# A change to a kernel

A Trainium2 kernel in Tile. Each change is traced through the code before it is run; then its result is given, and at the end why.

## The inputs

From the reference program:

~~~python
D_MODEL = 2048
BATCH = 1
SEQ = 256
DEPTH = 1
HEAD_DIM = 128
MLA_HEADS = D_MODEL // (2 * HEAD_DIM)
MOBA_HEADS = D_MODEL // (2 * HEAD_DIM)
MLA_NOPE = 128
MLA_ROPE = 64
MLA_V = 128
KV_RANK = 512
MOBA_BLOCK = 256
MOBA_TOPK = 3
Q_CHUNK = 128
MOBA_Q_CHUNK = 64
PLE_DIM = 256
ROPE_THETA = 10000.0
EPS = 1e-6
NEG = -1e30
D_FF = -(-8 * D_MODEL // (3 * 256)) * 256
MLA_Q_COLS = MLA_HEADS * (MLA_NOPE + MLA_ROPE)
MOBA_W = MOBA_HEADS * HEAD_DIM
MLA_OUT = MLA_HEADS * MLA_V
MIX_WIDTH = MLA_OUT + MOBA_W
IN_COLS = MLA_Q_COLS + KV_RANK + MLA_ROPE + 3 * MOBA_W
kernel_name = "hybrid_mla_moba_parallel_heads"
_drawn_inputs = setup_inputs
def setup_inputs(seed: int = 0) -> dict:
    key = jax.random.key(seed)
    ks = jax.random.split(key, 20)
    f32 = jnp.float32
    def w(k, shape, fan_in):
        return jax.random.normal(k, shape, f32) * (fan_in ** -0.5)
    def gain(k, shape):
        return 1.0 + 0.02 * jax.random.normal(k, shape, f32)
    x = jax.random.normal(ks[0], (BATCH, SEQ, D_MODEL), f32)
    p = jax.random.normal(ks[1], (DEPTH, BATCH, SEQ, PLE_DIM), f32)
    positions = jnp.broadcast_to(jnp.arange(SEQ, dtype=jnp.int32)[None, :], (BATCH, SEQ))
    return {
        "x": x,
        "p": p,
        "positions": positions,
        "attn_norm": gain(ks[2], (DEPTH, D_MODEL)),
        "w_in": w(ks[3], (DEPTH, D_MODEL, IN_COLS), D_MODEL),
        "kv_norm": gain(ks[4], (DEPTH, KV_RANK)),
        "w_ukv": w(ks[5], (DEPTH, KV_RANK, MLA_HEADS * (MLA_NOPE + MLA_V)), KV_RANK),
        "w_o": w(ks[6], (DEPTH, MIX_WIDTH, D_MODEL), MIX_WIDTH),
        "ffn_norm": gain(ks[7], (DEPTH, D_MODEL)),
        "w_gate": w(ks[8], (DEPTH, D_MODEL, D_FF), D_MODEL),
        "w_up": w(ks[9], (DEPTH, D_MODEL, D_FF), D_MODEL),
        "w_down": w(ks[10], (DEPTH, D_FF, D_MODEL), D_FF),
        "ple_norm": gain(ks[11], (DEPTH, D_MODEL)),
        "w_ple_gate": w(ks[12], (DEPTH, D_MODEL, D_MODEL), D_MODEL),
        "w_ple_proj": w(ks[13], (DEPTH, PLE_DIM, D_MODEL), PLE_DIM),
        "final_norm": gain(ks[14], (D_MODEL,)),
    }
def setup_inputs(seed=0):
    import zlib
    import numpy as np
    out = dict(_drawn_inputs(seed))
    spreads = {}
    factors = {'attn_norm': 8.0, 'kv_norm': 8.0, 'ffn_norm': 4.21, 'ple_norm': 8.0, 'final_norm': 2.786}
    for name, (base, spread) in spreads.items():
        noise = np.random.default_rng([zlib.crc32(name.encode()), seed]).standard_normal(out[name].shape)
        drawn = base * np.exp(spread * noise) if base else spread * noise
        out[name] = __import__('jax').numpy.asarray(drawn.astype(out[name].dtype))
    for name, factor in factors.items():
        out[name] = (out[name] * factor).astype(out[name].dtype)
    return out
~~~

## The kernel

This version passes the check below. Parts that the changes do not touch are left out, as marked.

~~~python
from contextlib import ExitStack
import concourse.bass as bass
import concourse.tile as tile
from concourse import mybir
from concourse._compat import with_exitstack
F32 = mybir.dt.float32
F32R = mybir.dt.float32r
BF = mybir.dt.bfloat16
I32 = mybir.dt.int32
AF = mybir.ActivationFunctionType
ALU = mybir.AluOpType
AX = mybir.AxisListType
PSUM = bass.MemoryType.PSUM
SEQ, D = 256, 2048
NT = SEQ // 128
KD = D // 128
HM, HB = 8, 8
NOPE, ROPE, DH = 128, 64, 128
RANK, PLE, DFF = 512, 256, 5632
C_KV = HM * (NOPE + ROPE)
C_PE = C_KV + RANK
C_QB = C_PE + ROPE
C_KB = C_QB + HB * DH
C_VB = C_KB + HB * DH
EPS = 1e-6
NEG = -1e30
MAGIC = 12582912.0
TWO_PI = 6.283185307179586
@with_exitstack
def kernel_body(ctx, tc, x, p, positions, attn_norm, w_in, kv_norm, w_ukv, w_o, ffn_norm,
                             w_gate, w_up, w_down, ple_norm, w_ple_gate, w_ple_proj, final_norm,
                             inv_freq, out):
    nc = tc.nc
    ctx.enter_context(tc.manual_schedule())
    const = ctx.enter_context(tc.tile_pool(name="const", bufs=1))
    wpool = ctx.enter_context(tc.tile_pool(name="wpool", bufs=3))
    big = ctx.enter_context(tc.tile_pool(name="big", bufs=1))
    work = ctx.enter_context(tc.tile_pool(name="work", bufs=2))
    small = ctx.enter_context(tc.tile_pool(name="small", bufs=2))
    psum = ctx.enter_context(tc.tile_pool(name="psum", bufs=1, space=PSUM))
    bank = [psum.tile([128, 512], F32, name=f"bank{i}") for i in range(8)]
    B = {"acc": bank[0:4], "rot": bank[4:8], "next": 0}
    def obank():
        b = B["rot"][B["next"] % len(B["rot"])]
        B["next"] += 1
        return b
    def swap_banks():
        n, rot = B["next"] % len(B["rot"]), B["rot"]
        B["acc"], B["rot"], B["next"] = rot[n:] + rot[:n], B["acc"], 0
    aT = [big.tile([128, KD, SEQ], F32R, name=f"aT{i}") for i in range(2)]
    xt = big.tile([128, NT, D], F32, name="x", tag="xh")
    x_v = x.rearrange("b (t q) d -> q (b t) d", q=128)
    def load_x(dst, c0, c1):
        nc.sync.dma_start(dst[:, :, c0:c1], x_v[:, :, c0:c1])
    jp = const.tile([128, 128], I32, name="jp")
    nc.gpsimd.iota(jp, pattern=[[1, 128]], base=0, channel_multiplier=-1)
    tabs = big.tile([128, 1152], F32, name="tabs", tag="tabs")
    cos, sin = (tabs[:, i:i + 128].rearrange("q (t f) -> q t f", t=NT) for i in (0, 128))
    kpeT, mask, inv, growa, growb = tabs[:, 256:512], tabs[:, 512:896], tabs[:, 896:960], tabs[0:16, 1024:1152], tabs[0:36, 1024:1152]
    nc.sync.dma_start(growa, attn_norm.rearrange("o (k q) -> (o k) q", q=128))
    load_x(xt, 0, 256)
    posi = const.tile([128, NT], I32, name="posi")
    def load_small():
        nc.gpsimd.tensor_copy(inv[:, 0:1], xt[:, 0, 256:257])
        nc.gpsimd.dma_start(inv, bass.AP(tensor=inv_freq.tensor, offset=inv_freq.offset, ap=[[0, 128], [1, 64]]))
        nc.gpsimd.dma_start(posi, positions.rearrange("o (t q) -> q (o t)", q=128))
        for g, r0, n in ((kv_norm, 0, 4), (ffn_norm, 4, 16), (ple_norm, 20, 16)):
            nc.gpsimd.dma_start(growb[r0:r0 + n], g.rearrange("o (k q) -> (o k) q", q=128))
    warm = const.tile([128, 1], F32, name="warm0")
    nc.vector.memset(warm, 0.0)
    nc.scalar.copy(warm, warm)
    ident = const.tile([128, 128], F32, name="ident")
    nc.vector.tensor_scalar(ident, jp, 0.0, None, op0=ALU.is_equal)
    nc.vector.memset(mask[:, 128:256], 0.0)
    nc.vector.tensor_scalar(mask[:, 0:128], jp, 0.0, NEG, op0=ALU.is_gt, op1=ALU.mult)
    nc.vector.tensor_scalar(mask[:, 256:384], jp, 0.0, NEG, op0=ALU.is_gt, op1=ALU.mult)
    gain = const.tile([128, 52], F32, name="gain")
    def gains(rows, c0):
        n = rows.shape[0]
        b = obank()
        nc.tensor.transpose(b[:, 0:n], rows, ident[:n, :n])
        nc.vector.tensor_copy(gain[:, c0:c0 + n], b[:, 0:n])
    zero = work.tile([128, 512], BF, name="junk", tag="junk")
    nc.vector.memset(zero, 0.0)
    def warm_up(n):
        wb = obank()
        for _ in range(n):
            nc.tensor.matmul(wb, zero[:, 0:128], zero, start=True, stop=True)
    warm_up(4)
    gains(growa, 0)
    G_ATT, G_KV, G_FFN, G_PLE = 0, 16, 20, 36
    def split_psum(hi, lo, ps, scale=None):
        if scale is None:
            nc.scalar.copy(hi, ps)
            nc.vector.tensor_tensor(lo, ps, hi.bitcast(F32), op=ALU.subtract)
        else:
            nc.scalar.mul(hi, ps, scale)
            nc.vector.scalar_tensor_tensor(lo, ps, scale, hi.bitcast(F32), op0=ALU.mult, op1=ALU.subtract)
    def act_transpose(src, k0, g0, dst, kd0=None, scaled=False, sums=None):
        kd0 = k0 if kd0 is None else kd0
        part = src[:, :, k0 * 128:k0 * 128 + 256]
        if scaled:
            part = S["nrm"][:, (k0 // 2) % 2]
        b = obank()
        for i in range(2):
# ... lines 106 to 108 left out
        if sums is None:
            for i in range(2):
                split_psum(dst[0][:, kd0 + i, :], dst[1][:, kd0 + i, :], b[:, i * 256:(i + 1) * 256],
                           gain[:, g0 + k0 + i:g0 + k0 + i + 1])
            return
        whole, some = S["nrm"][:, 2], S["nrm"][:, 3]
        for i in range(2):
            nc.scalar.mul(whole[:, i], b[:, i * 256:(i + 1) * 256], gain[:, g0 + k0 + i:g0 + k0 + i + 1])
        split_psum(dst[0][:, kd0:kd0 + 2, :], dst[1][:, kd0:kd0 + 2, :], whole)
        a11, a21, a12, a22 = (whole[:, i, t * 128:(t + 1) * 128] for i in range(2) for t in range(2))
        some = some.rearrange("q a (b c) -> q (a b) c", b=2)[:, 0:3]
# ... lines 120 to 125 left out
    def square_sum(src, acc):
        junk = work.tile([128, 512], BF, name="junk", tag="junk")
        nc.scalar.activation(junk[:, :src.shape[-1]], src, AF.Square, accum_out=acc)
    def make_rstd(ss, n, name):
        nt = ss.shape[1]
        v = small.tile([128, nt], F32, name="rs_v", tag="rs_v")
        nc.vector.tensor_reduce(v, ss, axis=AX.X, op=ALU.add)
        nc.vector.tensor_scalar(v, v, 1.0 / n, EPS, op0=ALU.mult, op1=ALU.add)
        s = small.tile([128, nt], F32, name="rs_s", tag="rs_s")
        nc.scalar.activation(s, v, AF.Sqrt)
        y = small.tile([128, nt], F32, name="rs_y", tag="rs_y")
        nc.vector.reciprocal(y, s)
        e = small.tile([128, nt], F32, name="rs_e", tag="rs_e")
# ... lines 139 to 141 left out
        r = const.tile([128, nt], F32, name=name)
        nc.vector.tensor_tensor(r, y, e, op=ALU.mult)
        return r
    units = []
    class Unit:
        pass
    def group(name, srcs, ks, chunks, lhs, evac, pool=None, singles=0, per=2, sums=None, sevens=(), adding=(),
              order=None, swap=False, bank0=0, deep=False):
        pairs = [ks[i:i + 1] for i in range(singles)] + [ks[i:i + per] for i in range(singles, len(ks), per)]
        st = {"banks": None, "begun": set()}
        for i, pr in enumerate(pairs):
            u = Unit()
            u.name, u.srcs, u.ks, u.chunks, u.lhs, u.st = name, srcs, pr, chunks, lhs, st
            u.first, u.last, u.evac, u.pool = i == 0, i == len(pairs) - 1, evac, pool
            u.order = order or [(c, t) for c in range(len(chunks)) for t in range(NT)]
            u.idx, u.store, u.again = i, None, None
            u.strassen, u.sevens_first, u.sevens_end = i in sevens, i in sevens[:1], i in sevens[-1:]
            u.mixed, u.sums, u.swap, u.bank0, u.deep, u.adding = len(sevens) > 0, sums, swap, bank0, deep, i in adding
            units.append(u)
    raw = {}
    RING = 12
    raws = [wpool.tile([128, 2048], F32, name=f"raw{i}", tag=f"raw{i}", bufs=1) for i in range(3)]
    ring = [wpool.tile([128, RING * 512], F32R, name=f"ring{p}", tag=f"ring{p}", bufs=1) for p in "hl"]
    more = []
    asking = [-1]
    def load(i):
        if i >= len(units) or units[i].again or i in raw:
            return
        u = units[i]
        u.asked = asking[0]
        n = sum(c1 - c0 for _, c0, c1 in u.srcs)
        nk = len(u.ks)
        if u.raw >= len(raws):
            raws.append(big.tile([128, 2048], F32, name=f"raw{u.raw}", tag=f"f1{'hl'[u.raw - 3]}"))
        r = raws[u.raw][:, 0:nk * n].rearrange("q (k c) -> q k c", k=nk)
        o = 0
        for w, c0, c1 in u.srcs:
            k0 = u.ks[0]
            nc.sync.dma_start(r[:, :, o:o + c1 - c0],
                              w[k0 * 128:(k0 + nk) * 128, c0:c1].rearrange("(k q) c -> q k c", q=128))
            o += c1 - c0
        raw[i] = r
    class Job:
        pass
    jobs, turns = [], []
    def plan(wide):
        last, at = {}, 0
        def job(i, kind, kks, places):
            nonlocal at
            u, jb = units[i], Job()
            jb.unit, jb.kind, jb.kks, jb.turn, jb.first = i, kind, kks, len(turns), None
            if u.store:
                jb.wait = len(turns) - 3
            else:
                top = RING + 4 if u.deep else RING
                while at >= top or (at < RING < at + places) or at + places > top:
                    at = 0 if at + 1 >= top else at + 1
                jb.first = at
                jb.wait = max(last.get(x, -1) for x in range(at, at + places))
                for x in range(at, at + places):
                    last[x] = len(turns)
                at += places
            jobs.append(jb)
            return jb
        order = [0, 1, 2]
        for i, u in enumerate(units):
            u.turns = []
            if u.again:
                continue
            if i == wide + 3:
                order = [3, 4] + order
            u.raw = order.pop(0)
            order.append(u.raw)
            nch, nk = len(u.chunks), len(u.ks)
            if u.strassen:
                todo = [[("11 22", (0,), 2)], [("21", (0,), 1)], [("t3 t1", (0,), 2)], [("t2 t4", (0,), 2)]]
            elif u.store or u.adding or not u.mixed:
                todo = [[("", tuple(range(nk)), nk * nch)]]
            else:
                todo = [[("", (kk,), nch)] for kk in range(nk)]
                if u.last:
                    todo = [[x for y in todo for x in y]]
            for t in todo:
                u.turns.append([job(i, *x) for x in t])
                turns.append(i)
    def parts_of(jb):
        u = units[jb.unit]
        if not hasattr(jb, "h"):
            c = sum(b - a for _, a, b in u.srcs)
            n = {"": c * len(jb.kks), "21": 512}.get(jb.kind, 1024)
            if jb.first is None:
                hl = [x.rearrange("q k c -> q (k c)") for x in parts_tile("wf", u.store, (len(jb.kks), c))]
            elif jb.first >= RING:
                if not more:
                    more.extend(big.tile([128, 2048], F32R, name=f"more{p}", tag=f"f2{p}") for p in "hl")
                o = (jb.first - RING) * 512
                hl = [x[:, o:o + n] for x in more]
            else:
                hl = [x[:, jb.first * 512:jb.first * 512 + n] for x in ring]
            jb.h, jb.l = hl
            for j, kk in enumerate(jb.kks if not jb.kind else ()):
                u.parts = getattr(u, "parts", {})
                u.parts[kk] = [x[:, j * c:j * c + c] for x in hl]
        return jb.h, jb.l
    def raw_of(jb):
        f = raw[jb.unit].rearrange("q k c -> q (k c)")
        c = f.shape[1] // len(units[jb.unit].ks)
        c0, c1 = {"11 22": (512, 1536), "21": (1536, 2048), "t3 t1": (0, 1024), "t2 t4": (1024, 2048),
                  "": (jb.kks[0] * c, (jb.kks[-1] + 1) * c)}[jb.kind]
        return f[:, c0:c1]
    def by_row_tile(n, *aps):
        return [x.rearrange("q (k c) -> q k c", k=n) for x in aps]
    def split_hi(jb, c0=0, c1=None, n=1):
        h, l, r = by_row_tile(n, *parts_of(jb), raw_of(jb))
        if units[jb.unit].adding:
            nc.scalar.mul(l, r, -1.0)
            nc.gpsimd.dma_start(l, r, accum_op=ALU.add)
        nc.scalar.copy(h[:, :, c0:c1], r[:, :, c0:c1])
    def split_lo(jb, c0=0, c1=None, n=1):
        if units[jb.unit].adding:
            return
        h, l, r = by_row_tile(n, *parts_of(jb), raw_of(jb))
        tt = nc.vector.tensor_tensor
        tt(l[:, :, c0:c1], r[:, :, c0:c1], h[:, :, c0:c1].bitcast(F32), op=ALU.subtract)
        if jb.kind in ("11 22", "21"):
            f = raw[jb.unit].rearrange("q k c -> q (k c)")
            b12, b11, b22, b21 = (f[:, 512 * j:512 * j + 512] for j in range(4))
            if jb.kind == "11 22":
                tt(b11, b12, b11, op=ALU.subtract)
                tt(b12, b12, b22, op=ALU.subtract)
                tt(b22, b22, b11, op=ALU.subtract)
            else:
                tt(b21, b21, b22, op=ALU.subtract)
    def split(jb):
        split_hi(jb)
        split_lo(jb)
    def three(b, xs, h, l, start, stop):
        xh, xl = xs
        nc.tensor.matmul(b, xh, h, start=start, stop=False)
        nc.tensor.matmul(b, xl, h, start=False, stop=False)
        nc.tensor.matmul(b, xh, l, start=False, stop=stop)
    def take_banks(u):
        banks = u.st["banks"] = u.st["banks"] or {}
        for j, ct in enumerate(u.order):
            if ct not in banks:
                banks[ct] = B["acc"][(j + u.bank0) % 4] if u.pool is None else obank()
    def begins(u, key):
        new = key not in u.st["begun"]
        u.st["begun"].add(key)
        return new
    def product(u, kks):
        end = u.last and kks[-1] == len(u.ks) - 1
        take_banks(u)
        parts = u.parts if not u.again else units[u.again].parts
        for c, t in u.order:
            c0, c1 = u.chunks[c]
            b = u.st["banks"][c, t][:, 0:c1 - c0]
            for kk in kks:
                h, l = parts[kk]
                three(b, u.lhs(u.ks[kk], t), h[:, c0:c1], l[:, c0:c1], begins(u, (c, t)), end and kk == kks[-1])
            if end:
                if u.mixed and u.evac is not gate_add:
                    us = S["U"][:, t, c0:c1]
                    nc.vector.tensor_tensor(us, us, b, op=ALU.add)
                    u.evac(c, t, c0, c1, us)
                else:
                    u.evac(c, t, c0, c1, b)
        if end and u.mixed:
            B["acc"], B["rot"], B["next"] = u.st["free"], [u.st["banks"][ct] for ct in u.order], 0
        elif end and u.swap:
            swap_banks()
    def seven(u, turn):
        st = u.st
        if turn == 0 and u.sevens_first:
            take_banks(u)
            n = B["next"] % 4
            st["free"] = B["rot"][n:] + B["rot"][:n]
            B["rot"], B["next"] = [st["banks"][0, 1]] if u.first else [], 0
            st.update(zip(("m1", "m7", "m5", "m6"), st["free"]))
        h, l = u.turns[turn][0].h, u.turns[turn][0].l
# ... lines 322 to 325 left out
        alone = {"m2": (1, 0), "m3": (0, 0), "m4": (1, 1)}
        for q, (m, xs) in enumerate(todo):
            b = st["banks"][alone[m]] if m in alone else st[m]
            three(b, xs, h[:, 512 * q:512 * q + 512], l[:, 512 * q:512 * q + 512], begins(u, alone.get(m, m)),
                  u.sevens_end and m not in alone)
        if turn == 3 and u.sevens_end:
            U = S["U"] = big.tile([128, NT, 1024], F32, name="U", tag="vb")
# ... lines 333 to 338 left out
            tt(c2[:, 1], c1[:, 1], st["m5"], op=ALU.add)
            B["rot"], B["next"] = st["free"], 0
    tasks, posts = [], []
    def add(gen, wait=0, front=False):
        tasks.insert(0 if front else len(tasks), [wait, gen])
    def step():
        for tk in list(tasks):
            if tk[0] > 0:
                tk[0] -= 1
                continue
            try:
                d = next(tk[1])
                tk[0] = (d or 1) - 1
            except StopIteration:
                tasks.remove(tk)
    def lhs_of(tiles):
        return lambda k, t: (tiles[0][:, k, t * 128:(t + 1) * 128], tiles[1][:, k, t * 128:(t + 1) * 128])
    def rotary_tables():
        pos = const.tile([128, NT], F32, name="pos")
        nc.gpsimd.tensor_copy(pos, posi)
        scr = work.tile([128, 4, NT, 64], F32, name="ra", tag="ra", bufs=1)
        ang, n, nh, pr = (scr[:, i] for i in range(4))
        eng = nc.gpsimd
        for t in range(NT):
            eng.tensor_scalar(ang[:, t], inv, pos[:, t:t + 1], None, op0=ALU.mult)
# ... lines 364 to 380 left out
        PI = 3.1415925
# ... lines 382 to 387 left out
    def rope(x1, x2, cs, sn, shape, o1=None, o2=None):
        n = 1
        for s in shape[1:]:
            n *= s
        names = "abc"[:len(shape) - 1]
        pat = f"q ({' '.join(names)}) -> q {' '.join(names)}"
        kw = {m: s for m, s in zip(names, shape[1:])}
        a = work.tile([128, 512], F32, name="ra", tag="ra", bufs=1)
# ... lines 396 to 406 left out
    att = big.tile([128, 3072], F32, name="att", tag="att")
    turn = {"P": 0, "pT": 0}
    rb_tile, kp_tile = att[:, 2304:2816], att[:, 2816:3072]
    def attention_tile(kind):
        n = turn[kind]
        turn[kind] += 1
        o = (n % 4) * 384 if kind == "P" else 1536 + (n % 2) * 384
        return att[:, o:o + 384]
    def scores(scale, qT, kT, qpe, pT):
# ... lines 416 to 422 left out
        P = attention_tile("P")
        nc.vector.scalar_tensor_tensor(P, s[:, 0:384], scale, mask, op0=ALU.mult, op1=ALU.add)
        nm = small.tile([128, 2], F32, name="nm", tag="nm")
        sm = small.tile([128, 2], F32, name="sm", tag="sm")
        cols = ((0, 128), (128, 384))
        for q, (c0, c1) in enumerate(cols):
            nc.vector.tensor_reduce(nm[:, q:q + 1], P[:, c0:c1], axis=AX.X, op=ALU.max, negate=True)
        for q, (c0, c1) in enumerate(cols):
            nc.scalar.activation(P[:, c0:c1], P[:, c0:c1], AF.Exp, bias=nm[:, q:q + 1],
                                 accum_out=sm[:, q:q + 1])
        yield 1
        ri = small.tile([128, 2], F32, name="ri", tag="ri")
        nc.vector.reciprocal(ri, sm)
        for q, (c0, c1) in enumerate(cols):
            nc.scalar.mul(P[:, c0:c1], P[:, c0:c1], ri[:, q:q + 1])
        yield 2
# ... lines 439 to 442 left out
    def values(v, pT, oT):
        o = obank()
        nc.tensor.matmul(o[:, 0:256], v(0), pT[:, 0:256], start=True, stop=False)
        nc.tensor.matmul(o[:, 128:256], v(1), pT[:, 256:384], start=False, stop=True)
        split_psum(oT[0], oT[1], o[:, 0:256])
# ... lines 448 to 451 left out
        def alloc():
            t.append(attention_tile("pT"))
            return t[0]
# ... lines 455 to 460 left out
    def head_moba(hh):
        def alloc():
            if "pTb" not in S:
                S["pTb"] = big.tile([128, 8, 384], F32, name="pTb", tag="xh")
            return S["pTb"][:, hh]
        yield from scores(DH ** -0.5, S["qk"][0][:, hh], S["qk"][1][:, hh], None, alloc)
        yield 1
        S["doneB"] += 1
    S = {"done": 0, "doneB": 0}
    ssx = const.tile([128, NT, 4], F32, name="ssx")
    ssc = const.tile([128, NT, 1], F32, name="ssc")
    def x_stats(j):
        for t in range(NT):
            square_sum(xt[:, t, j * 512:(j + 1) * 512], ssx[:, t, j:j + 1])
# ... lines 475 to 483 left out
                def rx():
                    S["rx"] = make_rstd(ssx, D, "rx")
# ... lines 486 to 488 left out
    def stage_tile(n):
        return big.tile([128, NT, n], F32, name="stage", tag="stage")
    def cs_b(tab, t, nh, half):
        src = tab[:, t, ::(64 // half)] if half != 64 else tab[:, t, :]
        return src[:, None, :].to_broadcast([128, nh, half])
    def after_ga():
        def g():
            st = S["ga"]
            S["qpT"] = big.tile([128, 2, 4, SEQ], F32, name="qpT", tag="f1l")
            ckt = big.tile([128, 2, 4, SEQ], F32R, name="ckvT", tag="f1h")
            ck = [ckt[:, 0], ckt[:, 1]]
            S["ckvT"] = ck
            for t in range(NT):
                square_sum(st[:, t, 0:512], ssc[:, t, 0:1])
            kp = kp_tile.rearrange("q (t a b) -> q t a b", t=NT, a=2)
            pe = st[:, :, 512:576]
            for i in range(2):
                rope(pe[:, :, 0:32], pe[:, :, 32:64], cos[:, :, ::2], sin[:, :, ::2], [128, NT, 32],
                     kp[:, :, i, 0:32], kp[:, :, i, 32:64])
            yield 1
            S["rc"] = make_rstd(ssc, RANK, "rc")
            act_transpose(st, 0, G_KV, ck)
            act_transpose(st, 2, G_KV, ck)
            yield 1
            b = obank()
            for t in range(NT):
                nc.tensor.transpose(b[:, t * 128:(t + 1) * 128], kp[:, t].rearrange("q a b -> q (a b)"), ident)
            nc.scalar.copy(kpeT, b[:, 0:256])
        add(g())
    def transpose_heads(src, col, n, dst):
        for i0 in range(0, n, 2):
            b = obank()
            for i in range(2):
                for t in range(NT):
                    nc.tensor.transpose(b[:, (2 * i + t) * 128:(2 * i + t + 1) * 128],
                                        src[:, t, col(i0 + i):col(i0 + i) + 128], ident)
            nc.scalar.copy(dst[:, i0:i0 + 2, :], b.rearrange("q (a s) -> q a s", a=2))
            yield 1
    def qk_tile():
        if "qk" not in S:
            S["qk"] = [big.tile([128, 8, SEQ], F32, name=f"qk{i}", tag=f"f2{'hl'[i]}") for i in range(2)]
        return S["qk"]
    def after_q_mla(half):
        def g():
            st = S["q"]
            qk = qk_tile()
            qpT = S["qpT"][:, half]
            qp = qpT[:, 0:2].rearrange("q i s -> q (i s)").rearrange("q (t h r) -> q t h r", t=NT, h=4)
            s4 = st.rearrange("q t (h r) -> q t h r", h=4)
            for t in range(NT):
                rope(s4[:, t, :, 128:160], s4[:, t, :, 160:192], cs_b(cos, t, 4, 32), cs_b(sin, t, 4, 32),
                     [128, 4, 32], qp[:, t, :, 0:32], qp[:, t, :, 32:64])
            yield 1
            yield from transpose_heads(st, lambda i: i * 192, 4, qk[0][:, 4 * half:4 * half + 4])
            b = obank()
            for j in range(2):
                for t in range(NT):
                    nc.tensor.transpose(b[:, (2 * j + t) * 128:(2 * j + t + 1) * 128],
                                        qp[:, t, 2 * j:2 * j + 2, :].rearrange("q a b -> q (a b)"), ident)
            for i in range(2):
                nc.gpsimd.memset(qpT[64 - 64 * i:128 - 64 * i, i::2], 0.0)
                nc.scalar.copy(qpT[64 * i:64 * i + 64, i::2], b[64 * i:64 * i + 64].rearrange("q (h s) -> q h s", h=2))
        add(g())
    def after_kv(half):
        def g():
            st = S["kv", half]
            qk = S["qk"]
            yield 1
            yield from transpose_heads(st, lambda i: i * 256, 4, qk[1][:, 4 * half:4 * half + 4])
            yield 1
            for i in range(4):
                add(head_mla(half, i), 0, True)
                yield 1
        add(g())
    def after_qk_moba(half):
        def g():
            st = S["qkb"]
            qk = S["qk"]
            s8 = st.rearrange("q t (h r) -> q t h r", r=128)
            for h0 in (0, 4):
                for t in range(NT):
                    sh = s8[:, t, h0:h0 + 4]
                    rope(sh[:, :, 0:64], sh[:, :, 64:128], cs_b(cos, t, 4, 64), cs_b(sin, t, 4, 64), [128, 4, 64])
                    yield 1
            yield 1
            while S["done"] < 4 + 4 * half:
                yield 1
            q = transpose_heads(st, lambda i: i * 128, 4, qk[0][:, 4 * half:4 * half + 4])
            k = transpose_heads(st, lambda i: 512 + i * 128, 4, qk[1][:, 4 * half:4 * half + 4])
            for _ in zip(q, k):
                yield 1
            while S["done"] < 8:
                yield 1
            for i in range(4):
                add(head_moba(4 * half + i), 0, True)
                if half == 0 or i != 1:
                    yield 1
        add(g())
    def parts_tile(name, slot, shape=(8, SEQ)):
        return [big.tile([128, *shape], F32R, name=name + s, tag=f"{slot}{s}") for s in "hl"]
    def after_v_moba():
        def g():
            S["oB"] = parts_tile("oB", "f1")
            v = S["vb"]
            for hh in range(8):
                while S["doneB"] <= hh:
                    yield 1
                values(lambda kt: v[:, kt, hh * 128:(hh + 1) * 128], S["pTb"][:, hh],
                       (S["oB"][0][:, hh, :], S["oB"][1][:, hh, :]))
                if hh % 2 == 1:
                    yield 1
            S["h"] = big.tile([128, NT, D], F32, name="h", tag="xh")
            for j in range(4):
                load_x(S["h"], j * 512, j * 512 + 512)
        add(g(), 1)
    def simple_evac(key, alloc, rstd, after, nb=4):
        left = {"n": nb}
        def f(c, t, c0, c1, b):
            if left["n"] == nb:
                S[key] = alloc()
            nc.scalar.mul(S[key][:, t, c0:c1], b, S[rstd][:, t:t + 1])
            left["n"] -= 1
            if left["n"] == 0:
                after()
        return f
# ... lines 614 to 617 left out
    def kv_alloc(half):
        if "uv" not in S:
            S["uv"] = big.tile([128, 2, NT, 1024], F32, name="uv", tag="xh")
        return S["uv"][:, half]
    def oM_alloc():
        S["oM"] = parts_tile("oM", "f0")
    oM_alloc()
    def ck_l(k, t):
        return lhs_of(S["ckvT"])(k, t)
    def ga_evac(c, t, c0, c1, b):
        if "ga" not in S:
            S["ga"] = stage_tile(576)
            S["vb"] = big.tile([128, NT, 1024], F32, name="vb", tag="vb")
        r = S["rx"][:, t:t + 1]
        if c == 0:
            nc.scalar.mul(S["ga"][:, t, 0:512], b, r)
        else:
            nc.scalar.mul(S["ga"][:, t, 512:576], b[:, 0:64], r)
            nc.scalar.mul(S["vb"][:, t, 0:384], b[:, 64:448], r)
            if t == 1:
                after_ga()
# ... lines 639 to 642 left out
          simple_evac(("kv", 0), lambda: kv_alloc(0), "rc", lambda: after_kv(0)))
    group("q1", [(wi, 768, 1536)], K16, [(0, 384), (384, 768)], a_l,
          simple_evac("q", lambda: stage_tile(768), "rx", lambda: after_q_mla(1)))
    group("u1", [(wu, 1024, 2048)], [0, 1, 2, 3], C2, ck_l,
          simple_evac(("kv", 1), lambda: kv_alloc(1), "rc", lambda: after_kv(1)))
    group("qk0", [(wi, C_QB, C_QB + 512), (wi, C_KB, C_KB + 512)], K16, C2, a_l,
          simple_evac("qkb", lambda: stage_tile(1024), "rx", lambda: after_qk_moba(0)))
    group("qk1", [(wi, C_QB + 512, C_KB), (wi, C_KB + 512, C_VB)], K16, C2, a_l,
          simple_evac("qkb", lambda: stage_tile(1024), "rx", lambda: after_qk_moba(1)))
    def v_evac(c, t, c0, c1, b):
        nc.scalar.mul(S["vb"][:, t, 384 + c0:384 + c1], b, S["rx"][:, t:t + 1])
        if (c, t) == (1, 1):
            after_v_moba()
    group("v", [(wi, C_VB + 384, C_VB + 1024)], K16, [(0, 320), (320, 640)], a_l, v_evac)
    def o_l(k, t):
        tl = S["oM"] if k < 8 else S["oB"]
        return lhs_of(tl)(k % 8, t)
    ssh = const.tile([128, NT, 4], F32, name="ssh")
    ssp = const.tile([128, NT, 4], F32, name="ssp")
    ssf = const.tile([128, NT, 5], F32, name="ssf")
    def add_evac(col0, ss, after):
        left = {"n": 4}
        def f(c, t, c0, c1, b):
            h = S["h"]
            hs = h[:, t, col0 + c0:col0 + c1]
            nc.vector.tensor_tensor(hs, hs, b, op=ALU.add)
            if ss is not None:
                q = (col0 + c0) // 512
                square_sum(hs, ss[:, t, q:q + 1])
            left["n"] -= 1
            if left["n"] == 0 and after is not None:
                after()
        return f
    def add_later(col0, after):
        left = {"n": 4}
        def f(c, t, c0, c1, b):
            if left["n"] == 4:
                S["copied"] = big.tile([128, NT, 1024], F32, name="copied", tag="vb")
            nc.scalar.copy(S["copied"][:, t, c0:c1], b)
            left["n"] -= 1
            if left["n"] == 0:
                nc.gpsimd.dma_start(S["h"][:, :, col0:col0 + 1024], S["copied"], accum_op=ALU.add)
                if after is not None:
                    after()
        return f
    def norm_half(k0, g0, ss=None, name=None):
        def after():
            def g():
                for k in range(k0, k0 + 8, 2):
                    act_transpose(S["h"], k, g0, aT)
                    if k == k0 and ss is not None:
                        S[name] = make_rstd(ss, D, name)
                    if k % 4 == 2:
                        yield 1
            add(g(), 1)
        return after
    SEVENS = 4
    def ffn_norm_half(k0):
        def after():
            def g():
                if k0 == 0:
                    S["nrm"] = stage_tile(1024).rearrange("q t (a b) -> q (t a) b", a=2).rearrange(
                        "q n (u v) -> q n u v", u=2)
                    S["sums"] = big.tile([128, 2, 4, 3, 128], F32R, name="sums", tag="att")
                    if SEVENS > 4:
                        S["sums4"] = big.tile([128, 2, SEVENS - 4, 3, 128], F32R, name="sums4", tag="tabs")
                    S["s4"] = big.tile([128, SEVENS, 128], F32, name="s4", tag="vb")
                    S["rs"] = make_rstd(ssh[:, :, 0:2], D // 2, "rs")
                    yield 1
                def scale(k):
                    for t in range(NT):
                        nc.scalar.mul(S["nrm"][:, (k // 2) % 2, t], S["h"][:, t, k * 128:k * 128 + 256], S["rs"][:, t:t + 1])
                scale(k0)
                if k0:
                    scale(k0 + 2)
                yield 1
                for k in range(k0, k0 + 8, 2):
                    sums = [*(sums_of(k, i) for i in range(2)), S["s4"][:, k // 2]] if k // 2 < SEVENS else None
                    act_transpose(S["h"], k, G_FFN, aT, scaled=True, sums=sums)
                    nx = k + (4 if k0 else 2)
                    if nx < k0 + 8:
                        scale(nx)
                    if k == 8:
                        rf = make_rstd(ssh, D, "rf0")
                        S["rf"] = const.tile([128, NT], F32, name="rf")
                        nc.vector.reciprocal(S["rf"], S["rs"])
                        nc.vector.tensor_tensor(S["rf"], S["rf"], rf, op=ALU.mult)
                    yield 1
            add(g(), 1 if k0 == 0 else 0)
        return after
    def sums_of(k, i):
        return S["sums"][:, i, k // 2] if k < 8 else S["sums4"][:, i, k // 2 - 4]
    def a_sums(k, j):
        if j == 3:
            return tuple(aT[i][:, k, 128:256] for i in range(2))
        return tuple(sums_of(k, i)[:, j] for i in range(2))
    def fourth_sums():
        split_psum(*(aT[i][:, 0:2 * SEVENS:2, 128:256] for i in range(2)), S["s4"])
    group("wo0", [(wo, 0, 1024)], K16, C2, o_l, add_evac(0, ssh, ffn_norm_half(0)))
    group("wo1", [(wo, 1024, 2048)], K16, C2, o_l, add_evac(1024, ssh, ffn_norm_half(8)), swap=True, deep=True)
    ffT = {}
    def gate_evac(c, t, c0, c1, b):
        if "ff" not in S:
            S["ff"] = stage_tile(1024)
        nc.scalar.activation(S["ff"][:, t, c0:c1], b, AF.Silu, scale=S["rf"][:, t:t + 1])
        if "s4" in S and (c, t) == (1, 1):
            fourth_sums()
            S.pop("s4")
    def gate_add(c, t, c0, c1, b):
        if "ff" not in S:
            S["ff"] = stage_tile(1024)
        nc.scalar.copy(S["ff"][:, t, c0:c1], b)
        if (c, t) == (0, 1):
            nc.gpsimd.dma_start(S["ff"], S["U"], accum_op=ALU.add)
            def silu():
                for i in range(NT):
                    nc.scalar.activation(S["ff"][:, i], S["ff"][:, i], AF.Silu, scale=S["rf"][:, i:i + 1])
                yield 1
            add(silu(), 4)
    def up_evac(ci, n, nb):
        left = {"n": nb}
        def f(c, t, c0, c1, b, off=0):
            st = S["ff"][:, t, c0 - off:c1 - off]
            nc.vector.scalar_tensor_tensor(st, b, S["rf"][:, t:t + 1], st, op0=ALU.mult, op1=ALU.mult)
            left["n"] -= 1
            if left["n"] == 0:
                turned = ff_transpose(ci, n, S.pop("ff"))
                if 0 < ci < 5:
                    S["turned"] = turned
                else:
                    add(turned, 1)
        return f
    def ff_transpose(ci, n, st):
        if ci == 5:
            ft = big.tile([128, 2, 6, SEQ], F32R, name="ffT", tag="att")
# ... lines 778 to 785 left out
                                        st[:, t, (k + i) * 128:(k + i + 1) * 128], ident)
            split_psum(tl[0][:, k:k + 2, :], tl[1][:, k:k + 2, :], b.rearrange("q (a s) -> q a s", a=2))
            if k % 4 == 2:
                yield 1
    def ff_l(k, t):
        ci, kk = divmod(k, 8)
        return lhs_of(ffT[ci])(kk, t)
    wg, wup, wd = w_gate[0], w_up[0], w_down[0]
    def mixed(name, order=((1, 0), (0, 0), (1, 1), (0, 1))):
        pairs = {'g0': '0 1 2 3 4 5 6 7'}.get(name, '4 5 S0 S1 6 S2 S3 7').split()
        n = [int(x.strip("S+")) for x in pairs]
        sevens = tuple(i for i, x in enumerate(pairs) if x[0] == "S")
        return dict(ks=[2 * x + i for x in n for i in range(2)], chunks=C2, lhs=a_l, sums=a_sums, sevens=sevens,
                    adding=tuple(i for i, x in enumerate(pairs) if x[-1] == "+"), order=list(order) if sevens else None,
                    swap=not sevens, deep=True)
    def gate(ci):
        group(f"g{ci}", [(wg, ci * 1024, ci * 1024 + 1024)], evac=gate_add if ci else gate_evac, **mixed(f"g{ci}"))
    def up(ci):
        group(f"u{ci}", [(wup, ci * 1024, ci * 1024 + 1024)], evac=up_evac(ci, 1024, 4), **mixed(f"u{ci}"))
    def gate_up(ci):
        c0 = ci * 1024
        ue = up_evac(ci, 512, 2)
        def both(c, t, a0, a1, b):
            if c == 0:
                gate_evac(c, t, a0, a1, b)
            else:
                ue(c, t, a0, a1, b, 512)
        group(f"gu{ci}", [(wg, c0, DFF), (wup, c0, DFF)], evac=both,
              **mixed(f"gu{ci}", order=((0, 0), (1, 0), (0, 1), (1, 1))))
    def down(k0, k1, name, ss=None, after=(None, None), halves=(0, 1)):
        for hc in halves:
            group(f"{name}{hc}", [(wd, hc * 1024, hc * 1024 + 1024)], list(range(k0, k1)), C2, ff_l,
                  (add_evac(hc * 1024, ss, after[hc]) if ss is not None else add_later(hc * 1024, after[hc])), swap=True, deep=True)
    for ci in range(5):
        gate(ci)
        if ci:
            down(8 * ci - 8, 8 * ci, f"d{ci}", halves=(0,))
        up(ci)
        if ci:
            down(8 * ci - 8, 8 * ci, f"d{ci}", after=(None, lambda: add(S.pop("turned"), 1)), halves=(1,))
    gate_up(5)
    down(32, 44, "dl", ssp, [norm_half(8 * hc, G_PLE, ssp if hc else None, "rp") for hc in range(2)])
    def p_l(k, t):
        return lhs_of([ffT[5][0][:, 4:6], ffT[5][1][:, 4:6]])(k, t)
    p_v = p[0, 0].rearrange("(t q) e -> q t e", q=128)
    def p_load():
        st = work.tile([128, NT, PLE], F32, name="ra", tag="ra", bufs=1)
        nc.sync.dma_start(st, p_v)
        fg = big.tile([128, D], F32, name="fg", tag="vb")
        S["fg"] = fg
        nc.sync.dma_start(fg, bass.AP(tensor=final_norm.tensor, offset=final_norm.offset, ap=[[0, 128], [1, D]]))
        yield 3
        b = obank()
        for i in range(2):
            for t in range(NT):
                nc.tensor.transpose(b[:, (2 * i + t) * 128:(2 * i + t + 1) * 128],
                                    st[:, t, i * 128:(i + 1) * 128], ident)
        split_psum(ffT[5][0][:, 4:6], ffT[5][1][:, 4:6], b.rearrange("q (a s) -> q a s", a=2))
    wpg, wpp = w_ple_gate[0], w_ple_proj[0]
    PE_B = {}
    def pe_evac(hc):
        def f(c, t, c0, c1, b):
            for o in range(0, 1024, 512):
                if c0 == o:
                    PE_B[hc * 1024 + c0, t] = b
        return f
    def pg_bank(b, t, col, n, off=0):
        st = S["sg"][:, t, col % 1024:col % 1024 + n]
        hs = S["h"][:, t, col:col + n]
        nc.scalar.activation(st, b[:, off:off + n], AF.Sigmoid, scale=S["rp"][:, t:t + 1])
        nc.vector.tensor_tensor(st, st, PE_B[col // 512 * 512, t][:, off:off + n], op=ALU.mult)
        nc.vector.tensor_tensor(hs, hs, st, op=ALU.add)
    def h_stats(t, col, n, i):
        square_sum(S["h"][:, t, col:col + n], ssf[:, t, i:i + 1])
    def times_gain(t, col):
        hs = S["h"][:, t, col:col + 512]
        nc.vector.tensor_tensor(hs, hs, S["fg"][:, col:col + 512], op=ALU.mult)
    def pg_evac(base):
        def f(c, t, c0, c1, b):
            if "sg" not in S:
                S["sg"] = stage_tile(1024)
            col = base + c0
            pg_bank(b, t, col, 512)
            def later():
                h_stats(t, col, 512, col // 512)
                yield 2
                times_gain(t, col)
            add(later(), 1)
            if base == 0 and (c, t) == (1, 1):
                S.pop("sg")
        return f
    def pg_last(c, t, c0, c1, b):
        h, col = S["h"], 1536
        v0 = small.tile([128, 1], F32, name="v0", tag="v0")
# ... lines 880 to 883 left out
        warm = small.tile([128, 1], F32, name="warm", tag="warm")
# ... lines 885 to 889 left out
        v1 = small.tile([128, 1], F32, name="v1", tag="v1")
        nc.vector.scalar_tensor_tensor(v1, ssf[:, t, 3:4], 1.0 / D, v0, op0=ALU.mult, op1=ALU.add)
        v = small.tile([128, 1], F32, name="v", tag="v")
        nc.vector.scalar_tensor_tensor(v, ssf[:, t, 4:5], 1.0 / D, v1, op0=ALU.mult, op1=ALU.add)
        s = small.tile([128, 1], F32, name="s", tag="s")
        nc.scalar.activation(s, v, AF.Sqrt)
        y = small.tile([128, 1], F32, name="y", tag="y")
        nc.vector.reciprocal(y, s)
        e = small.tile([128, 1], F32, name="e", tag="e")
# ... lines 899 to 902 left out
        r = small.tile([128, 1], F32, name="r", tag="r")
# ... lines 904 to 911 left out
    for base, n in ((0, 1024), (1024, 512)):
        group(f"pg{base}", [(wpg, base, base + n)], K16, C2[:n // 512], a_l, pg_evac(base), per=2048 // n)
        units_pe = len(units) - (3 if base else 4)
        group(f"pe{base}", [(wpp, base, base + 1024)], [0, 1], C2, p_l, pe_evac(base // 1024), pool="o")
        units.insert(units_pe, units.pop())
    n0 = len(units)
    group("pgf", [(wpg, 1536, 2048)], K16, [(0, 512)], a_l, pg_last, per=4, bank0=2)
    for t in range(NT):
        for i in range(4):
            if t:
                u = Unit()
                u.__dict__.update(units[n0 + i].__dict__)
                u.again = n0 + i
                units.append(u)
            units[n0 + 4 * t + i].order = [(0, t)]
            units[n0 + 4 * t + i].store = (None, "f2", None, "f0")[i] if not t else None
            units[n0 + 4 * t + i].bank0 = 2 + t
    wide = next(i for i, u in enumerate(units) if u.name == "g0")
    plan(wide)
    load(0)
    load(1)
    load_x(xt, 256, 512)
    load(2)
    load_small()
    load_x(xt, 512, 768)
    first = []
    for k in range(2):
        b = obank()
        first.append(b)
        for t in range(NT):
            nc.tensor.transpose(b[:, t * 128:(t + 1) * 128], xt[:, t, k * 128:(k + 1) * 128], ident)
    warm_up(4)
    split_psum(aT[0][:, 0, :], aT[1][:, 0, :], first[0][:, 0:256], gain[:, 0:1])
    split_hi(jobs[0], 0, 512)
    split_lo(jobs[0], 0, 512)
    split_psum(aT[0][:, 1, :], aT[1][:, 1, :], first[1][:, 0:256], gain[:, 1:2])
    split_hi(jobs[0], 512, 960)
    split_lo(jobs[0], 512, 960)
    split(jobs[1])
    add(prologue(), 1)
    nxt, j = 2, 0
    for i, u in enumerate(units):
        asking[0] = i
        load(i + 3)
        if i < 5:
            load_x(xt, 768 + 256 * i, 1024 + 256 * i)
        if u.name == "dl0" and u.idx == 2:
            add(p_load())
        for n in range(max(1, len(u.turns))):
            todo = []
            while nxt < len(jobs) and jobs[nxt].wait < j and jobs[nxt].unit <= i + 3 and \
                    (jobs[nxt].unit <= i + 2 or i >= wide and units[jobs[nxt].unit].asked < i):
                todo.append(jobs[nxt])
                nxt += 1
            summed = [jb for jb in todo if jb.kind in ("t3 t1", "t2 t4") and
                      any(x.unit == jb.unit and x.kind in ("11 22", "21") for x in todo)]
            ahead = [jb for jb in todo if jb not in summed] if i >= 5 else []
            for jb in ahead:
                split_hi(jb)
            if n % 2 == 0:
                step()
            for jb in todo:
                if i < 3:
                    for c0, c1 in units[jb.unit].chunks:
                        split_hi(jb, c0, c1, len(jb.kks))
                        split_lo(jb, c0, c1, len(jb.kks))
                    continue
                if jb not in ahead:
                    split_hi(jb)
                split_lo(jb)
            while posts:
                posts.pop()()
            done = jobs[nxt].unit - 1 if nxt < len(jobs) else len(units)
            for m in range(i + 4, min(done + 6, len(units)) if i >= wide else min(done + 4, wide + 3)):
                load(m)
            if u.strassen:
                seven(u, n)
            else:
                product(u, [kk for jb in u.turns[n] for kk in jb.kks] if u.turns else range(len(u.ks)))
            j += not u.again
_INS = ["x", "p", "positions", "attn_norm", "w_in", "kv_norm", "w_ukv", "w_o", "ffn_norm", "w_gate", "w_up",
        "w_down", "ple_norm", "w_ple_gate", "w_ple_proj", "final_norm"]
def kernel(**inputs):
    import numpy as np
    import concourse.bacc as bacc
    from concourse.bass_utils import run_bass_kernel_spmd
    nc = bacc.Bacc("TRN2", target_bir_lowering=False, num_devices=1)
    arrays, args = {}, []
    for name in _INS:
        a = np.ascontiguousarray(inputs[name])
        arrays[f"in_{name}"] = a
        args.append(nc.dram_tensor(f"in_{name}", a.shape, mybir.dt.from_np(a.dtype), kind="ExternalInput").ap())
    inv = (10000.0 ** (-(np.arange(64, dtype=np.float64) * 2.0 / 128.0))).astype(np.float32).reshape(1, 64)
    arrays["in_inv_freq"] = inv
    args.append(nc.dram_tensor("in_inv_freq", inv.shape, mybir.dt.from_np(inv.dtype), kind="ExternalInput").ap())
    o = nc.dram_tensor("out_h", (1, SEQ, D), F32, kind="ExternalOutput").ap()
# ... lines 1008 to 1012 left out
~~~

## The check

Each version is built for the chip and then run in the instruction-level simulator with its race detector on. The run must end, and the outputs must be finite and agree with the reference within bounds. A version can fail by a data race, a semaphore race, a deadlock, NaN or inf, wrong values, a read of memory that it has not written, or a refusal by the build. The simulator fills memory that was never written with NaN and refuses most reads of bytes that still belong to an earlier tile. Tile gives a tile its slot at its first write; tiles of one tag take their slots in the order in which the code first writes them, while other ready work may be reordered; a deadlock over slots is found when the kernel is built. The race detector takes semaphore waits and drains, with what follows from them, as order. Queue order serves between TensorE's matmuls and transposes, except in the row-tile case below; on another engine it does not order a compute instruction's write after an earlier compute instruction's read, whatever the distance. It also counts as data races, when nothing orders them, two engines on one PSUM bank and 32-partition quadrant, reads included; two matmuls from different row tiles of one tiling mode into one bank and quadrant; and two Pool instructions in which different Q7 cores both read or both write the same 16 partitions, the cores being counted from each operand's start partition. A wait on an engine's compute instruction covers its earlier compute instructions. Most reads of SBUF or PSUM bytes last written under another tensor's name are refused, padding included.

## Change 1, to the kernel above

~~~diff
--- before.py
+++ after.py
@@ -37,6 +37,7 @@
     big = ctx.enter_context(tc.tile_pool(name="big", bufs=1))
     work = ctx.enter_context(tc.tile_pool(name="work", bufs=2))
     small = ctx.enter_context(tc.tile_pool(name="small", bufs=2))
+    dram = ctx.enter_context(tc.tile_pool(name="dram", bufs=1, space=bass.MemoryType.DRAM))
     psum = ctx.enter_context(tc.tile_pool(name="psum", bufs=1, space=PSUM))
     bank = [psum.tile([128, 512], F32, name=f"bank{i}") for i in range(8)]
     B = {"acc": bank[0:4], "rot": bank[4:8], "next": 0}
@@ -193,8 +194,8 @@
             if u.store:
                 jb.wait = len(turns) - 3
             else:
-                top = RING + 4 if u.deep else RING
-                while at >= top or (at < RING < at + places) or at + places > top:
+                top = (RING + 8 if wide + 12 <= i < back else RING + 4) if u.deep else RING
+                while at >= top or any(at < x < at + places for x in (RING, RING + 4)) or at + places > top:
                     at = 0 if at + 1 >= top else at + 1
                 jb.first = at
                 jb.wait = max(last.get(x, -1) for x in range(at, at + places))
@@ -204,6 +205,7 @@
             jobs.append(jb)
             return jb
         order = [0, 1, 2]
+        back = next(i for i, u in enumerate(units) if u.name == "dl0")
         for i, u in enumerate(units):
             u.turns = []
             if u.again:
@@ -235,7 +237,9 @@
                 if not more:
                     more.extend(big.tile([128, 2048], F32R, name=f"more{p}", tag=f"f2{p}") for p in "hl")
                 o = (jb.first - RING) * 512
-                hl = [x[:, o:o + n] for x in more]
+                if o >= 2048 and len(more) == 2:
+                    more.extend(big.tile([128, 2, 2048], F32R, name="most", tag="xh")[:, p] for p in range(2))
+                hl = [x[:, o % 2048:o % 2048 + n] for x in more[2 * (o // 2048):][:2]]
             else:
                 hl = [x[:, jb.first * 512:jb.first * 512 + n] for x in ring]
             jb.h, jb.l = hl
@@ -681,7 +685,7 @@
             nc.scalar.copy(S["copied"][:, t, c0:c1], b)
             left["n"] -= 1
             if left["n"] == 0:
-                nc.gpsimd.dma_start(S["h"][:, :, col0:col0 + 1024], S["copied"], accum_op=ALU.add)
+                nc.gpsimd.dma_start(S["hd"][:, :, col0:col0 + 1024], S["copied"], accum_op=ALU.add)
                 if after is not None:
                     after()
         return f
@@ -728,6 +732,9 @@
                         nc.vector.reciprocal(S["rf"], S["rs"])
                         nc.vector.tensor_tensor(S["rf"], S["rf"], rf, op=ALU.mult)
                     yield 1
+                if k0:
+                    S["hd"] = dram.tile([128, NT, D], F32, name="hd")
+                    nc.gpsimd.dma_start(S["hd"], S["h"])
             add(g(), 1 if k0 == 0 else 0)
         return after
     def sums_of(k, i):
@@ -824,6 +831,9 @@
         if ci:
             down(8 * ci - 8, 8 * ci, f"d{ci}", after=(None, lambda: add(S.pop("turned"), 1)), halves=(1,))
     gate_up(5)
+    def h_back():
+        S["h"] = big.tile([128, NT, D], F32, name="h", tag="xh")
+        nc.gpsimd.dma_start(S["h"], S["hd"])
     down(32, 44, "dl", ssp, [norm_half(8 * hc, G_PLE, ssp if hc else None, "rp") for hc in range(2)])
     def p_l(k, t):
         return lhs_of([ffT[5][0][:, 4:6], ffT[5][1][:, 4:6]])(k, t)
@@ -955,6 +965,8 @@
         load(i + 3)
         if i < 5:
             load_x(xt, 768 + 256 * i, 1024 + 256 * i)
+        if u.name == "dl0" and u.idx == 1:
+            h_back()
         if u.name == "dl0" and u.idx == 2:
             add(p_load())
         for n in range(max(1, len(u.turns))):
~~~

### Trace

1. The diff, hunk by hunk.
- Hunk 1: new pool `dram`, bufs=1, in DRAM.
- Hunk 2: in `job`, `top` becomes `RING + 8` = 20 for deep units with `wide + 12 <= i < back`; jobs may not straddle place 12 or 16.
- Hunk 3: `back` is the index of the first `dl0` unit.
- Hunk 4: `parts_of` extends `more` with views of `most`, [128, 2, 2048] F32R, tag `xh`, pool `big`; offsets become `o % 2048` into pair `o // 2048`.
- Hunk 5: the accumulating DMA of `add_later` targets `S["hd"]`.
- Hunk 6: `ffn_norm_half(8)` ends by allocating `hd` and copying `S["h"]` into it.
- Hunks 7 and 8: `h_back` allocates a new `h` on tag `xh` and loads it from `hd`, at `dl0` idx 1.
No PSUM bank and no explicit semaphore is touched.

2. Unit numbers, counted from `wide`. Gate and up groups have 16 ks at `per=2`, so 8 units; each `down` half over 8 ks has 4 units. `g0` is +0..7, `u0` +8..15, `g1` +16..23, `d10` +24..27, `u1` +28..35, `d11` +36..39. Each of ci = 1..4 takes 24 units, ending at +111; `gu5` is +112..119, so `back` = `wide` + 120. `back` is assigned before the loop that calls `job`, so the closure finds it.

3. Is `hd` written before it is accumulated into, and is `h` finished before `xh` is wanted? The task of `ffn_norm_half(8)` is added with wait 0 at the last evacuation of `wo1`, unit `wide` - 1. The `g0` units are not mixed and have one turn, hence one `step()` each. At +0 `scale(8)` and `scale(10)` run; at +1..+4 k = 8, 10, 12, 14; at +5 `nc.gpsimd.dma_start(S["hd"], S["h"])` copies all 2 × 2048 columns. The first `add_later` DMA comes at +27. Jobs are split only while `jobs[nxt].unit <= i + 3`, so a job of unit +12 appears at i ≥ +9. Both uses follow the copy, which is the last printed access to the old `h`.

4. Operands of the new DMAs. `hd`, `h` and `copied` are all F32, so nothing is cast. The Trainium skill, DMA: Bandwidth & Descriptors, ties accumulation to the GpSimd queue and warns that an accumulate beside another access of the same bytes loses data, and that a shared queue gives no order. The DMAs are on `nc.gpsimd`, and `hd` is a pool tile whose accesses Tile orders by semaphore: copy, then four accumulates per column half, then the read in `h_back`. The neighbour on that queue, `gate_add`'s accumulate into `ff`, touches other tiles. The waits on the old `h` that hunk 5 removes are replaced by those on `hd`.

5. Space. `most` is 2 × 2048 × 4 = 16384 bytes per partition, the same as `h` at [128, 2, 2048] F32. The `xh` slot keeps its size.

6. Does any job land on places 16..19? From +12 the jobs are: `u0` idx 4 (pair 6, plain, mixed) 2 + 2 places; idx 5 and idx 6 (`S2`, `S3`) 2, 1, 2, 2 each; idx 7 2 + 2. The starting `at` depends on groups whose lines are left out, so the exact job is not fixed here. The skipping rule decides it. With `top` = 20, `at` returns to 0 only through `at + 1 >= top`, that is from 19 or above. No job may satisfy `at < 16 < at + places`, so the cursor stops exactly at 16: from 14 with 2 places it ends at 16; from 15 with 2 places, 15 < 16 < 17 moves it to 16. At 16 the test reads 16 ≥ 20 false, no straddle, 16 + places ≤ 20 for places up to 4. The job is accepted with `jb.first` = 16. Over 108 units this happens on every lap.

7. Indices for that job. `o` = (16 - 12) × 512 = 2048, so `o >= 2048 and len(more) == 2` holds; places 12..15 came earlier and filled `more` with two entries. `more[2:][:2]` is selected at offset 0. For first = 18, `o % 2048` = 1024 and n = 1024 ends at 2048; a `down` job has 4 places and n = 2 × 1024 = 2048 from offset 0. All slices stay inside the view.

8. How many tiles does the new line allocate? It reads `more.extend(big.tile([128, 2, 2048], F32R, name="most", tag="xh")[:, p] for p in range(2))`. In a generator expression only `range(2)` is evaluated once; the element, including the `big.tile(...)` call, is evaluated for each p. Two tiles result: A, seen through `[:, 0]` as `more[2]`, and B, seen through `[:, 1]` as `more[3]`. The line above it also makes two tiles, but under tags `f2h` and `f2l`, one slot each. Here both carry `tag="xh"`, no `bufs` is passed, and `big` has `bufs=1`. A and B share one slot.

9. First trip through that job. `jb.h` lies in A and `jb.l` in B. `split_hi` issues `nc.scalar.copy(h[:, :, c0:c1], r[:, :, c0:c1])`: the first write of A, which takes the slot once the copy of step 3 releases the old `h`. Could `split_lo` return early? `adding` collects pairs ending in "+", and neither `'0 1 2 3 4 5 6 7'` nor `'4 5 S0 S1 6 S2 S3 7'` has one; `down` passes no `adding`. So `tt(l[...], r[...], h[...].bitcast(F32), op=ALU.subtract)` is traced. It is the first write of B and needs the `xh` slot, which is free only when A is released. A's release waits for all its accessors, and this very instruction reads A. The matmuls of `three` that read `h` on later laps are accessors as well, and they queue behind `nc.tensor.matmul(b, xh, l, ...)`, which needs B. The cycle is B's first write → release of A → B's first write, and no ordering of the other work breaks it.

10. Remaining place: `h_back`. At i = `back` + 1 every product of units below `back` has been traced, and jobs from `back` on use a `top` of at most 16, where `at >= top` sends a cursor of 16..20 to 0. So no view of `most` is used after the new `h` is written. The last accumulate, `d41`, ends at +111, before the reload. `add_evac` reads `S["h"]` at call time, first at `dl0` idx 5 (12 ks, 6 units), and gets the new tile, wholly written by the reload. This part holds. `pg_last` and `ff_transpose` are partly left out and are not relied on.

11. Weighing. Spill, accumulation in DRAM, ring indices, space and reload close in steps 3 to 7 and 10. The one fault is in steps 8 and 9: two live tiles on a one-slot tag, with a single VectorE instruction reading the first and first-writing the second. Step 6 shows the path is taken whatever the starting place, so it is certain on every schedule. It is a deadlock over slots, which is found when the kernel is built, before any simulation could report a race or a stale read. The forecast is failure by deadlock.

Verdict before the run: it deadlocks (chance of passing: 3 in 100).

### Result

The version deadlocked.

~~~text
DeadlockException: Deadlock detected!
Tile most_3300 (needed by I-3304, InstTensorTensor from kernel.py::269) is waiting for a slot of tag 'xh' of pool 'big' (bufs=1); all of that tag's slots are held by most_3299.
If the tiles on a line above must be live at the same time, raise bufs= for their tag or give some of them another tag.
  line 1020, in kernel: with tile.TileContext(nc) as tc:
~~~

## Trying a fix

Steps 8 and 9 found it: most_3299 is tile A, holding the one `xh` slot (bufs=1), and most_3300 is tile B, whose first write is I-3304, the subtraction in `split_lo`. The repair must allocate `most` once and take both views from it.

~~~diff
--- before.py
+++ after.py
@@ -239,5 +239,6 @@
                 o = (jb.first - RING) * 512
                 if o >= 2048 and len(more) == 2:
-                    more.extend(big.tile([128, 2, 2048], F32R, name="most", tag="xh")[:, p] for p in range(2))
+                    most = big.tile([128, 2, 2048], F32R, name="most", tag="xh")
+                    more.extend(most[:, p] for p in range(2))
                 hl = [x[:, o % 2048:o % 2048 + n] for x in more[2 * (o // 2048):][:2]]
             else:
~~~

One allocation gives both views the same slot, so the subtraction no longer waits for a release that waits for itself. The tile takes 16384 bytes per partition, as `h` does, so space is unchanged. Its first write follows the copy to `hd`, and its last read is traced before `h_back`. What remains is what the deadlock hid: the accumulates into DRAM and the reload, which were never simulated. Their order closes in the printed lines, so a pass is likely. Chance of passing: 87 in 100.

The patched version passed the check.

The pass confirms that one allocation removes the deadlock and that the spill to `hd`, the accumulates and the reload satisfy the check together; it proves no hunk alone, and the patched version was not run on a chip. The patch cures the fault: it adds no order and gives up no part of the change. The printed lines show no other place with this slip.

## Why change 1 failed

The rule comes from the message: tiles of one tag that must be live at the same time need as many slots as there are tiles, or separate tags. Before the change, the `more.extend` line also made two tiles, but tags `f2h` and `f2l` gave each its own slot. Views of one tile need only one slot.

On a chip. The build stops while the instructions are being ordered, so no program exists and nothing reaches a chip.

The trace in hindsight. Steps 8 and 9 decided it, and both hold: one counts the `tile` calls, the other follows the slot through `split_hi` and `split_lo`. Step 6 left the starting place open because earlier groups are left out; the message settles that a job does reach places 16 to 19. Steps 3, 4 and 10, on the spill to `hd`, the accumulation and `h_back`, could not be tested by a build that stopped; the patched version keeps those lines and passed in the simulator only.

To carry over. When a change takes several views of one new tile inside a generator or loop, count how many times `tile(...)` is actually called. Compare the number of those tiles that must be live at the same time with the tag's `bufs`. One instruction that reads one tile and first writes another is such a case.
